# Two-layer mixer stack with top-two and expert-choice mixture-of-experts, 512 tokens

A Trainium2 kernel in Tile, and a series of changes to it. Each change is traced through the code, then its result is given.

The kernel keeps 512 tokens of width 1024 in the SBUF tile `res` and adds to it in turn a recurrent and pooling mixer (`phase_a`), a top-two mixture of 16 experts (`phase_b`), a second mixer with an S5 scan and a gated MLP (`phase_c`), and an expert-choice mixture (`phase_d`). Most large products run on TensorE as three matmuls over a high and low split (`mm3`), accumulating in PSUM tiles named `mm` (5 slots) and `tp` (3 slots). `route1` gives each token two experts, a rank inside each expert and a weight; `phase_b` computes 96 rows per expert and stores them in the DRAM tile `yd`, from which indirect DMAs indexed by `slot` gather rows that VectorE scales by `w` into `res`. Assignments of rank 96 and above carry weight `ow` instead and are handled by `overflow`. Weights stream through rings of tiles, and the dependencies recorded for each tile give semaphore waits.

## The inputs

The reference program's inputs, by name, type and shape:

~~~text
x: float32 [1, 512, 1024]
norm1_g: float32 [1, 1024]
w_in: float32 [1, 1024, 4608]
pool_w: float32 [1, 4, 128, 128]
pool_scale: float32 [1, 512]
conv_w: float32 [1, 4, 1024]
conv_b: float32 [1, 1024]
rg_w_r: float32 [1, 16, 64, 64]
rg_b_r: float32 [1, 1024]
rg_w_i: float32 [1, 16, 64, 64]
rg_b_i: float32 [1, 1024]
rg_lambda: float32 [1, 1024]
proj_a: float32 [1, 512, 1024]
proj_b: float32 [1, 1024, 1024]
w_out: float32 [1, 1024, 1024]
norm2_g: float32 [1, 1024]
router_group_w: float32 [1, 1024, 4]
router_group_b: float32 [1, 4]
router_expert_w: float32 [1, 1024, 16]
router_expert_b: float32 [1, 16]
exp_w_gate: float32 [1, 16, 1024, 512]
exp_w_up: float32 [1, 16, 1024, 512]
exp_w_down: float32 [1, 16, 512, 1024]
norm_f_g: float32 [1024]
norm1_g_2: float32 [1, 1024]
w_in_2: float32 [1, 1024, 3328]
b_gate_2: float32 [1, 2048]
gmlp_ln_g_2: float32 [1, 512]
gmlp_ln_b_2: float32 [1, 512]
gmlp_w_s_2: float32 [1, 8, 128, 128]
gmlp_b_s_2: float32 [1, 8, 128]
s5_lam_re_2: float32 [1, 2, 16, 64]
s5_lam_im_2: float32 [1, 2, 16, 64]
s5_log_dt_2: float32 [1, 2, 16]
s5_b_re_2: float32 [1, 2, 16, 64, 16]
s5_b_im_2: float32 [1, 2, 16, 64, 16]
s5_c_re_2: float32 [1, 2, 16, 16, 64]
s5_c_im_2: float32 [1, 2, 16, 16, 64]
s5_d_2: float32 [1, 16, 16]
s5_w_glu_2: float32 [1, 256, 256]
s5_b_glu_2: float32 [1, 256]
w_up_a_2: float32 [1, 512, 1024]
w_up_b_2: float32 [1, 256, 1024]
w_out_2: float32 [1, 1024, 1024]
norm2_g_2: float32 [1, 1024]
w_router_2: float32 [1, 1024, 16]
w_gate_2: float32 [1, 16, 1024, 2048]
w_up_2: float32 [1, 16, 1024, 2048]
w_down_2: float32 [1, 16, 2048, 1024]
final_g_2: float32 [1024]
~~~

## The kernel

This version passes the check below. Parts that the changes do not touch are left out, as marked.

~~~python
import math
from contextlib import ExitStack
import numpy as np
import concourse.bass as bass
import concourse.tile as tile
from concourse import mybir
F32 = mybir.dt.float32
F32R = mybir.dt.float32r
BF = mybir.dt.bfloat16
I32 = mybir.dt.int32
AF = mybir.ActivationFunctionType
OP = mybir.AluOpType
AX = mybir.AxisListType
PSUM = bass.MemoryType.PSUM
DRAM = bass.MemoryType.DRAM
EPS = 1e-6
T, D = 512, 1024
NT, ND = T // 128, D // 128
WINDOWS = (2, 4, 8, 16)
COLS = {}
_n = 0
for _name, _w in [("pool_scale", 4), ("conv_w", 32), ("conv_b", 8), ("rg_b_r", 8),
# ... lines 23 to 25 left out
NCOLS = _n
CST = {}
# ... lines 28 to 32 left out
NCST = _n
def col(t, c0, n=1):
    return t[:, c0:c0 + n]
NMM = 5
class K:
    def __init__(self, ctx, tc, A, dbg):
        self.ctx, self.tc, self.nc, self.A, self.dbg = ctx, tc, tc.nc, A, dbg
        nc = tc.nc
        self.consts = ctx.enter_context(tc.tile_pool(name="consts", bufs=1))
        ps = ctx.enter_context(tc.tile_pool(name="ps", bufs=1, space=PSUM))
        self.mm = lambda: ps.tile([128, 512], F32, name="mm", bufs=NMM)
        self.tp = lambda: ps.tile([128, 512], F32, name="tp", bufs=8 - NMM)
        self.cst = self.consts.tile([128, NCST], F32, name="cst")
        nc.gpsimd.dma_start(self.cst, A["cst"])
        self.colp = self.consts.tile([128, NCOLS], F32, name="colp")
        nc.gpsimd.dma_start(self.colp, A["colp"])
        self.ident = self.c("ident")
        self.beforeb = self.consts.tile([128, 128], BF, name="beforeb")
        nc.vector.tensor_copy(self.beforeb, self.c("before"))
        self.onesb = self.consts.tile([128, 128], BF, name="onesb")
        nc.vector.memset(self.onesb, 1.0)
        self.tokb = self.consts.tile([128, 2 * NT], BF, name="tokb")
        nc.vector.tensor_copy(self.tokb, self.c("tokid"))
    def c(self, name):
        o, w = CST[name]
        return self.cst[:, o:o + w]
    def p(self, name, i=0, n=1):
        o, _ = COLS[name]
        return self.colp[:, o + i:o + i + n]
    def dump(self, name, ap):
        if self.dbg is not None and name in self.dbg:
            self.nc.gpsimd.dma_start(self.dbg[name], ap)
    def mark(self, name):
        if self.dbg is not None:
            self.dbg["_marks"].append((name, self.nc.next_id()))
    def split(self, hi, lo, x, scale=None):
        nc = self.nc
        if scale is None:
            nc.scalar.activation(hi, x, AF.Copy)
            nc.vector.tensor_tensor(lo, x, hi.bitcast(F32), op=OP.subtract)
        else:
            nc.scalar.activation(hi, x, AF.Copy, scale=scale)
            nc.vector.scalar_tensor_tensor(lo, x, scale, hi.bitcast(F32), op0=OP.mult, op1=OP.subtract)
    def wsplit(self, pool, raw):
        n = raw.shape[1]
        hi = pool.tile([128, 1024], F32R, name="whi")
        lo = pool.tile([128, 1024], F32R, name="wlo")
        self.split(hi[:, :n], lo[:, :n], raw)
        return hi[:, :n], lo[:, :n]
    def mm3(self, ps, l, r, start, stop):
        nc = self.nc
        nc.tensor.matmul(ps, l[0], r[0], start=start, stop=False)
        nc.tensor.matmul(ps, l[0], r[1], start=False, stop=False)
        self.last = nc.tensor.matmul(ps, l[1], r[0], start=False, stop=stop)
    def pool(self, ctx, name, bufs=1, **kw):
        return ctx.enter_context(self.tc.tile_pool(name=name, bufs=bufs, reuse_waits="tile", **kw))
    def norm(self, pool, h, x, grow):
        nc = self.nc
        junk = pool.tile([128, D], BF, name="njunk", bufs=1)
        ss = pool.tile([128, 1], F32, name="nss", bufs=2)
        nc.scalar.activation(junk, x, AF.Square, accum_out=ss)
        r = self.rstd(pool, ss, D, 1)
        nc.vector.scalar_tensor_tensor(h, x, r, grow, op0=OP.mult, op1=OP.mult)
    def trans(self, h):
        for d0 in range(0, ND, 4):
            pt = self.tp().rearrange("p (d t) -> p d t", d=4)
            for d in range(4):
                self.nc.tensor.transpose(pt[:, d], h[:, (d0 + d) * 128:(d0 + d + 1) * 128], self.ident)
            yield d0, pt
    def rstd(self, pool, ss, n, w):
        nc = self.nc
        v = pool.tile([128, w], F32, name="rs_v", bufs=2)
        nc.vector.tensor_scalar(v, ss, 1.0 / n, EPS, op0=OP.mult, op1=OP.add)
        s = pool.tile([128, w], F32, name="rs_s", bufs=2)
        nc.scalar.activation(s, v, AF.Sqrt)
        r = pool.tile([128, w], F32, name="rs_r", bufs=2)
        nc.vector.reciprocal(r, s)
        q = pool.tile([128, w], F32, name="rs_q", bufs=2)
# ... lines 111 to 115 left out
def row(k, pool, name, n, parts=128):
    t = pool.tile([parts, n], F32, name="row_" + name, bufs=1)
    ap = k.A[name]
    k.nc.gpsimd.dma_start(t, bass.AP(tensor=ap.tensor, offset=ap.offset, ap=[[0, parts], [1, n]]))
    return t
class Pieces:
    def __init__(self, k, ring, name, n):
        self.k, self.ring, self.ap, self.n, self.i, self.half, self.cur = k, ring, k.A[name], n, 0, 0, None
    def __call__(self, n=1024):
        if self.half == 0:
            self.cur = self.ring.tile([128, 2048], F32, name="wpc")
            self.k.nc.sync.dma_start(self.cur, self.ap[self.i])
            self.i += 1
        o = self.half * 1024
        self.half ^= 1
        return self.cur[:, o:o + n]
def phase_a(k, pa, mrg, res):
    tc, nc, A = k.tc, k.nc, k.A
    with ExitStack() as ctx:
        hp = k.pool(ctx, "a_h")
        hThi = hp.tile([128, ND, T], F32R, name="hThi")
        hTlo = hp.tile([128, ND, T], F32R, name="hTlo")
        yphi = hp.tile([128, 4, T], F32R, name="yphi")
        yplo = hp.tile([128, 4, T], F32R, name="yplo")
        ylhi = hp.tile([128, ND, T], F32R, name="ylhi")
        yllo = hp.tile([128, ND, T], F32R, name="yllo")
        wh = k.pool(ctx, "a_wh", 3)
        with ExitStack() as c2:
# ... lines 144 to 148 left out
            for t in range(NT):
                h = xp.tile([128, D], F32, name="h")
# ... lines 151 to 154 left out
        def zmm():
            hi, lo = k.wsplit(wh, pa())
            pz = k.mm()
            for d in range(ND):
                s = slice(d * 128, (d + 1) * 128)
                k.mm3(pz, (hi[:, s], lo[:, s]), (hThi[:, d], hTlo[:, d]), d == 0, d == ND - 1)
            return pz
        jp = k.pool(ctx, "a_j", 2)
        with ExitStack() as c2:
            wp = k.pool(c2, "a_w", 2)
            swp = k.pool(c2, "a_sw", 1)
            W = lambda name: wp.tile([128, 16 + T], F32, name=name)
            def small(i, n):
                raw = wp.tile([128, 256], F32, name="swr")
                nc.sync.dma_start(raw[:, :n], A["sw"][:, i * 128:i * 128 + n])
                hi = wp.tile([128, 256], F32R, name="swhi")
                lo = wp.tile([128, 256], F32R, name="swlo")
                k.split(hi[:, :n], lo[:, :n], raw[:, :n])
                return hi, lo
            lam = k.p("rg_lambda", 0, 8)
            sp = {n: swp.tile([128, 8], F32, name=f"sp_{n}") for n in ("ab", "e", "z", "z2", "q", "m", "cl", "ncl")}
# ... lines 176 to 190 left out
            hbr = swp.tile([128, 16], F32, name="hbr")
            nc.vector.tensor_scalar(hbr, k.p("rg_b_r", 0, 16), 0.5, None, op0=OP.mult)
            def lru1(c):
# ... lines 194 to 202 left out
                xhi = wp.tile([128, T], F32R, name="zhi")
                xlo = wp.tile([128, T], F32R, name="zlo")
# ... lines 205 to 236 left out
            def pool1(g):
# ... lines 238 to 254 left out
                zhi = wp.tile([128, T], F32R, name="zhi")
                zlo = wp.tile([128, T], F32R, name="zlo")
                k.split(zhi, zlo, z)
                return zhi, zlo
            def pool2(g, zhi, zlo):
                hi, lo = small(g, 128)
                py = k.mm()
                k.mm3(py, (hi[:, :128], lo[:, :128]), (zhi, zlo), True, True)
                k.split(yphi[:, g], yplo[:, g], py, scale=k.p("pool_scale", g))
# ... lines 264 to 273 left out
        mhi = mp.tile([128, ND, T], F32R, name="mhi")
        mlo = mp.tile([128, ND, T], F32R, name="mlo")
        s5 = {}
        with ExitStack() as c2:
# ... lines 278 to 281 left out
            for j in range(ND):
                ths = []
                for i in range(2):
                    pg = zmm()
                    t_ = jp.tile([128, T], F32, name=f"tg{i}")
# ... lines 287 to 302 left out
    return mhi, mlo, s5
def out_proj(k, wh, pieces, mhi, mlo, res, done):
    nc = k.nc
    def add(t, n, po):
        r = res[:, t, n * 512:(n + 1) * 512]
        nc.vector.scalar_tensor_tensor(r, po, 0.5, r, op0=OP.mult, op1=OP.add)
    def mm(po, t, q, hl):
        for i in range(2):
            d, s = 2 * q + i, slice(i * 512, (i + 1) * 512)
            ts_ = slice(t * 128, (t + 1) * 128)
            k.mm3(po, (mhi[:, d, ts_], mlo[:, d, ts_]), (hl[0][:, s], hl[1][:, s]), d == 0, d == ND - 1)
# ... lines 314 to 327 left out
def logits(k, pool, h, rw, ne, lg, t):
    nc = k.nc
    hT = pool.tile([128, ND, 128], F32, name="nhT", bufs=1)
    for d0, pt in k.trans(h):
        (nc.vector.tensor_copy if d0 else nc.scalar.copy)(hT[:, d0:d0 + 4], pt)
    pl = k.tp()
    for d in range(ND):
        nc.tensor.matmul(pl[:, :ne], hT[:, d], rw[:, d], start=d == 0, stop=d == ND - 1)
    nc.vector.tensor_copy(lg[:, t], pl[:, :ne])
S5OFF = -2000
CAP1 = 96
NOVER = -(-(T - CAP1) // 128)
def route1(k, pool, keep, lg, brow):
# ... lines 341 to 344 left out
    new = lambda name, shape, dt=F32: pool.tile(shape, dt, name="r_" + name)
# ... lines 346 to 349 left out
    def first(x, mx, name):
        e = new("f_" + name + "e", [128, NT, 4])
        tt(e, x, bc(mx, 4), OP.is_equal)
        tt(e, e, desc, OP.mult)
        m = new("f_" + name + "m", [128, NT])
        red(m, e, OP.max)
        o = new("f_" + name + "o", [128, NT, 4])
        tt(o, e, bc(m, 4), OP.is_equal)
        return o
# ... lines 359 to 367 left out
    sm = new("sm", [128, NT, 4, 4])
    tt(sm, lg[:, :, 4:20].rearrange("p t (g e) -> p t g e", g=4), og.unsqueeze(3).to_broadcast([128, NT, 4, 4]), OP.mult)
    sel = new("sel", [128, NT, 4])
    red(sel, sm.rearrange("p t g e -> p t e g"), OP.add)
# ... lines 372 to 374 left out
    s2 = new("s2", [128, NT, 4])
    ts(s2, o1, -3.0e38)
    tt(s2, s2, sel, OP.add)
    red(v2, s2, OP.max)
    o2 = first(s2, v2, "b")
    d = new("d", [128, NT])
    tt(d, v2, v1, OP.subtract)
    nc.scalar.activation(d, d, AF.Exp)
    den = new("den", [128, NT])
    ts(den, d, 1.0, op0=OP.add)
    tt(den, den, gs, OP.mult)
    w = keep.tile([128, 2, NT], F32, name="w1")
    nc.vector.reciprocal(w[:, 0], den)
    tt(w[:, 1], w[:, 0], d, OP.mult)
    O = []
# ... lines 390 to 393 left out
    M = new("M", [128, NT, 16])
    tt(M, O[0], O[1], OP.add)
    Mb = new("Mb", [128, NT, 16], BF)
    nc.vector.tensor_copy(Mb, M)
    pr = k.tp()
    for t in range(NT + 1):
        o = pr[:, t * 16:(t + 1) * 16]
        for u in range(t):
            nc.tensor.matmul(o, k.onesb, Mb[:, u], start=u == 0, stop=u == t - 1 and t == NT)
        if t < NT:
            nc.tensor.matmul(o, k.beforeb, Mb[:, t], start=t == 0, stop=True)
    rank = new("rank", [128, NT + 1, 16])
    nc.vector.tensor_copy(rank, pr[:, :(NT + 1) * 16].rearrange("p (t e) -> p t e", e=16))
    cnt = keep.tile([128, 1], F32, name="cnt")
    red(cnt, rank[:, NT], OP.max)
    cnti = keep.tile([128, 1], I32, name="cnti")
    nc.vector.tensor_copy(cnti, cnt)
    rk = keep.tile([128, NT, 16], F32, name="rk")
    tt(rk, rank[:, 0:NT], M, OP.mult)
    tt(rk, rk, M, OP.add)
    ts(rk, rk, -1.0, op0=OP.add)
    slot = keep.tile([128, 2, NT], I32, name="slot")
    oslot = keep.tile([128, 2, NT], I32, name="oslot")
    ow = keep.tile([128, 2, NT], F32, name="ow")
    for i in range(2):
        x = new(f"sx{i}", [128, NT, 16])
        tt(x, rank[:, 0:NT], O[i], OP.mult)
        y = new(f"sy{i}", [128, NT])
# ... lines 422 to 424 left out
        red(z, x, OP.add)
        q = new(f"sq{i}", [128, NT])
        ts(q, y, CAP1 - 1.0, op0=OP.min)
        nc.vector.scalar_tensor_tensor(slot[:, i], z, float(CAP1), q, op0=OP.mult, op1=OP.add)
        ts(q, y, -float(CAP1), 0.0, op0=OP.add, op1=OP.max)
        nc.vector.scalar_tensor_tensor(oslot[:, i], z, float(NOVER * 128), q, op0=OP.mult, op1=OP.add)
        ts(q, y, CAP1 - 0.5, op0=OP.is_gt)
        tt(ow[:, i], w[:, i], q, OP.mult)
        tt(w[:, i], w[:, i], ow[:, i], OP.subtract)
    return w, rk, slot, ow, oslot, cnti
def phase_b(k, nextw, h2, h2d, yd, rk):
    tc, nc = k.tc, k.nc
    C = CAP1
    with ExitStack() as ctx:
        xp = k.pool(ctx, "b_x", 2)
        wh = k.pool(ctx, "b_wh", 3)
        def onehot(e, dt):
            oh = xp.tile([128, NT, C], dt, name="oh" + ("b" if dt == BF else "f"), bufs=2 if dt == BF else 1)
            for t in range(NT):
                nc.vector.tensor_scalar(oh[:, t], k.c("slots")[:, :C], rk[:, t, e:e + 1], None, op0=OP.is_equal)
            return oh
        def xsplit(pts, xh):
            for d0, pt in pts:
                k.split(xh[0][:, d0:d0 + 4], xh[1][:, d0:d0 + 4], pt)
            return xh
        def newx():
            return (xp.tile([128, ND, C], F32R, name="xhi"), xp.tile([128, ND, C], F32R, name="xlo"))
        def from_rows(e):
            oh = onehot(e, F32)
            xh = newx()
            for d0 in range(0, ND, 4):
                pt = k.tp()[:, :4 * C].rearrange("p (d c) -> p d c", d=4)
                for d in range(4):
                    for t in range(NT):
                        nc.tensor.matmul(pt[:, d], h2[t][:, (d0 + d) * 128:(d0 + d + 1) * 128], oh[:, t],
                                         start=t == 0, stop=t == NT - 1)
                k.split(xh[0][:, d0:d0 + 4], xh[1][:, d0:d0 + 4], pt)
            return xh
        def gather(e):
            oh = onehot(e, BF)
            pi = k.tp()
            for t in range(NT):
                nc.tensor.matmul(pi[:C, 0:2], oh[:, t], k.tokb[:, 2 * t:2 * t + 2], start=t == 0, stop=t == NT - 1)
            f = xp.tile([128, 1], F32, name="idf")
            nc.vector.tensor_reduce(f[:C], pi[:C, 0:2], axis=AX.X, op=OP.add)
            i = xp.tile([128, 1], I32, name="idx", bufs=4)
            nc.vector.tensor_copy(i[:C], f[:C])
            xg = xp.tile([128, D], F32, name="xg", bufs=3)
            nc.gpsimd.indirect_dma_start(out=xg[:C], out_offset=None, in_=h2d[:, :],
                                         in_offset=bass.IndirectOffsetOnAxis(ap=i[:C, :1], axis=0))
            return xg
        def from_dram(xg):
            xh = newx()
            for d0 in range(0, ND, 4):
                pt = k.tp()[:, :4 * C].rearrange("p (d c) -> p d c", d=4)
                for d in range(4):
                    nc.tensor.transpose(pt[:, d], xg[:C, (d0 + d) * 128:(d0 + d + 1) * 128], k.ident[:C, :C])
                k.split(xh[0][:, d0:d0 + 4], xh[1][:, d0:d0 + 4], pt)
            return xh
        nrows = 2
        def rows(e):
            return from_rows(e) if e < nrows else from_dram(xg.pop(e))
        def product(xh, raw):
            pg = k.mm()[:C]
            for q in range(4):
                hi, lo = k.wsplit(wh, raw[:, q * 1024:(q + 1) * 1024])
                for d in range(2):
                    dd = q * 2 + d
                    s = slice(d * 512, (d + 1) * 512)
                    k.mm3(pg, (xh[0][:, dd], xh[1][:, dd]), (hi[:, s], lo[:, s]), dd == 0, dd == ND - 1)
            return pg
        def turn(sg):
            pt = k.tp()[:, :4 * C].rearrange("p (d c) -> p d c", d=4)
            for d in range(4):
                nc.tensor.transpose(pt[:, d], sg[:C, d * 128:(d + 1) * 128], k.ident[:C, :C])
            hhi = xp.tile([128, 4, C], F32R, name="hhi")
            hlo = xp.tile([128, 4, C], F32R, name="hlo")
            k.split(hhi, hlo, pt)
            return hhi, hlo
        def down(e, hh):
            raw = nextw()
            py = [k.mm()[:C] for i in range(2)]
            for q in range(4):
                hi, lo = k.wsplit(wh, raw[:, q * 1024:(q + 1) * 1024])
                for n in range(2):
                    s = slice(n * 512, (n + 1) * 512)
                    k.mm3(py[n], (hh[0][:, q], hh[1][:, q]), (hi[:, s], lo[:, s]), q == 0, q == 3)
            y = xp.tile([128, D], F32, name="y", bufs=2)
            for n in range(2):
                nc.scalar.activation(y[:C, n * 512:(n + 1) * 512], py[n], AF.Copy)
            nc.gpsimd.dma_start(yd[e * C:(e + 1) * C, :], y[:C])
        xh, xg, sg, hh = {0: rows(0)}, {}, {}, {}
        for e in range(17):
            for f in ([nrows, nrows + 1] if e == 0 else [e + nrows + 1]):
                if f < 16:
                    xg[f] = gather(f)
            if e < 16:
                pg = product(xh[e], nextw())
            if e:
                hh[e - 1] = turn(sg.pop(e - 1))
            if e + 1 < 16:
                xh[e + 1] = rows(e + 1)
            if e < 16:
                pu = product(xh.pop(e), nextw())
                x = xp.tile([128, 512], F32, name="sg", bufs=2)
                nc.scalar.activation(x[:C], pg, AF.Silu)
                nc.vector.tensor_tensor(x[:C], x[:C], pu, op=OP.mult)
                sg[e] = x
            if e:
                down(e - 1, hh.pop(e - 1))
def overflow(k, res, rk, ow, oslot, cnti, h2d, dp):
    tc, nc, A = k.tc, k.nc, k.A
    NO = NOVER
    idxd = dp.tile([16 * NO * 128, 1], I32, name="idxd")
    yo = dp.tile([16 * NO * 128, D], F32, name="yo")
    with tc.tile_critical():
        n = nc.values_load(cnti[0:1, 0:1], min_val=0, max_val=T)
    with tc.If(n > CAP1):
        with tc.tile_pool(name="v", bufs=2) as p:
            for e in range(16):
                for st in range(NO):
                    oh = p.tile([128, NT, 128], BF, name="voh")
                    for t in range(NT):
                        nc.vector.tensor_scalar(oh[:, t], k.c("slots"), CAP1 + 128.0 * st, rk[:, t, e:e + 1],
                                                op0=OP.add, op1=OP.is_equal)
                    pi = k.tp()
                    for t in range(NT):
                        nc.tensor.matmul(pi[:, 0:2], oh[:, t], k.tokb[:, 2 * t:2 * t + 2], start=t == 0, stop=t == NT - 1)
                    f = p.tile([128, 1], F32, name="vf")
                    nc.vector.tensor_reduce(f, pi[:, 0:2], axis=AX.X, op=OP.add)
                    i = p.tile([128, 1], I32, name="vi")
                    nc.vector.tensor_copy(i, f)
                    o = (e * NO + st) * 128
                    nc.gpsimd.dma_start(idxd[o:o + 128, :], i)
            with tc.For_i(0, 16, 1) as e:
                ws = []
                for i in range(3):
                    w = p.tile([128, 4096], F32, name=f"vw{i}", bufs=1)
                    nc.gpsimd.dma_start(w, A["wb"][bass.ds(e * 3 + i, 1)].rearrange("a p n -> p (a n)"))
                    ws.append(w)
                for st in range(NO):
                    i = p.tile([128, 1], I32, name="vi2")
                    nc.gpsimd.dma_start(i, idxd[bass.ds(e * (NO * 128) + st * 128, 128), :])
                    xg = p.tile([128, D], F32, name="vx")
                    nc.gpsimd.indirect_dma_start(out=xg, out_offset=None, in_=h2d[:, :],
                                                 in_offset=bass.IndirectOffsetOnAxis(ap=i[:, :1], axis=0))
                    xT = p.tile([128, ND, 128], F32, name="vxT")
                    for q in range(2):
                        pt = k.tp().rearrange("p (d c) -> p d c", d=4)
                        for d in range(4):
                            nc.tensor.transpose(pt[:, d], xg[:, (q * 4 + d) * 128:(q * 4 + d + 1) * 128], k.ident)
                        nc.vector.tensor_copy(xT[:, q * 4:q * 4 + 4], pt)
                    pg = [k.mm() for i in range(2)]
                    for m in range(2):
                        for d in range(ND):
                            nc.tensor.matmul(pg[m], xT[:, d], ws[m][:, d * 512:(d + 1) * 512],
                                             start=d == 0, stop=d == ND - 1)
                    sg = p.tile([128, 512], F32, name="vsg")
# ... lines 583 to 587 left out
                    hT = p.tile([128, 4, 128], F32, name="vhT")
                    nc.vector.tensor_copy(hT, pt)
                    y = p.tile([128, D], F32, name="vy")
# ... lines 591 to 597 left out
            for t in range(NT):
                for i in range(2):
                    g = p.tile([128, D], F32, name="vg")
                    nc.gpsimd.indirect_dma_start(out=g, out_offset=None, in_=yo[:, :],
                                                 in_offset=bass.IndirectOffsetOnAxis(ap=oslot[:, i, t:t + 1], axis=0))
                    nc.vector.scalar_tensor_tensor(res[:, t], g, ow[:, i, t:t + 1], res[:, t], op0=OP.mult, op1=OP.add)
def rev(ap):
    a = [list(d) for d in ap.ap]
    st, n = a[-1]
    return bass.AP(tensor=ap.tensor, offset=ap.offset + st * (n - 1), ap=a[:-1] + [[-st, n]])
def s5_pre(k, ctx, dp, out):
    tc, nc, A = k.tc, k.nc, k.A
    if True:
        p = k.pool(ctx, "s5a", 1, side="right")
        p2 = k.pool(ctx, "s5b", 1, side="right")
        prm = p.tile([128, 3, 16], F32, name="prm")
        nc.gpsimd.dma_start(prm, A["s5p"].rearrange("p (a b) -> p a b", a=3))
        bcm = p.tile([128, 4, 16, 16], F32, name="bcm")
# ... lines 616 to 621 left out
        def new(shape=(128, 16)):
            cnt[0] += 1
            return p.tile(list(shape), F32, name=f"v{cnt[0]}")
        def cmul(o, a, b, t1, t2, neg_im=False):
            tt(t1, a[0], b[0], OP.mult)
            tt(t2, a[1], b[1], OP.mult)
            tt(o[0], t1, t2, OP.subtract)
            tt(t1, a[0], b[1], OP.mult)
            tt(t2, a[1], b[0], OP.mult)
            if neg_im:
                stt(o[1], t1, -1.0, t2, OP.mult, OP.subtract)
            else:
                tt(o[1], t1, t2, OP.add)
# ... lines 635 to 710 left out
        for d in range(2):
            ds_ = slice(d * 8, d * 8 + 8)
            tab = p2.tile([128, 3, 8, 64], F32, name="tab")
            R = [rev(tab[:, i]) if d else tab[:, i] for i in range(2)]
            def rs(q, a, b):
                return rev(q[:, :, 64 - b:64 - a]) if d else q[:, :, a:b]
# ... lines 717 to 727 left out
            o = dp.tile([128, 1536], F32, name=f"s5tab{d}")
# ... lines 729 to 731 left out
            oo = dp.tile([128, 2048], F32, name=f"s5o{d}")
            out["O", d] = oo
            oe = dp.tile([128, 2048], F32, name=f"s5e{d}")
            out["E", d] = oe
            v1, v2 = (q.rearrange("p a b -> p (a b)").rearrange("p (a b c) -> p a b c", a=2, b=8) for q in (q1, q2))
            for c in range(4):
                cs_ = slice(d * 8 + 2 * c, d * 8 + 2 * c + 2)
                E = p2.tile([128, 2, 2, 8, 16], F32, name="E")
                O = p2.tile([128, 2, 2, 8, 16], F32, name="O")
# ... lines 741 to 748 left out
def s5_turn(k, ctx, dp, out):
# ... lines 750 to 752 left out
    for d in range(2):
        E = p.tile([128, 8, 2, 128], F32, name=f"E{d}")
        nc.gpsimd.dma_start(E.rearrange("p a b c -> p (a b c)"), out["E", d])
        Es.append(E)
    cc = p.tile([128, 2, 16, 16], F32, name="cc")
    nc.gpsimd.dma_start(cc, A["s5bc"].rearrange("p (a b c) -> p a b c", a=4, b=16)[:, 2:4])
    cb = p.tile([128, 2, 16, 2, 16], F32, name="cb")
# ... lines 760 to 764 left out
    dd = p.tile([128, 16], F32, name="s5dd")
    nc.gpsimd.dma_start(dd, A["s5d"])
    def products():
        Ks = []
        for d in range(2):
            og = dp.tile([128, 2048], F32, name=f"s5g{d}")
            out["G", d] = og
            Kt = p.tile([128, 16, 16], F32, name=f"Kt{d}")
            pk = k.tp()[:, :256]
            for i in range(8):
                pt = k.tp()[:, :256].rearrange("p (r q) -> p r q", r=2)
                for ri in range(2):
                    nc.tensor.transpose(pt[:, ri], Es[d][:, i, ri], k.ident)
                    nc.tensor.matmul(pk[:, i * 32:i * 32 + 32], Es[d][:, i, ri],
                                     cb[:, ri, d * 8 + i].rearrange("p a b -> p (a b)"), start=ri == 0, stop=ri == 1)
                nc.scalar.copy(Es[d][:, i], pt)
            nc.gpsimd.dma_start(og, Es[d].rearrange("p a b c -> p (a b c)"))
            nc.scalar.copy(Kt.rearrange("p a b -> p (a b)"), pk)
            Ks.append(Kt)
        tt = lambda o, a, b, op: nc.gpsimd.tensor_tensor(o, a, b, op=op)
        z = p.tile([128, 16, 16], F32, name="kz")
        nc.gpsimd.memset(z, 0.0)
        nc.gpsimd.dma_start(z[112:128], Ks[1][0:16])
        tt(Ks[0], Ks[0], z, OP.add)
        o16 = k.c("diag16")
        tt(z, dd.unsqueeze(2).to_broadcast([128, 16, 16]), o16[:, None, :].to_broadcast([128, 16, 16]), OP.mult)
        tt(Ks[0], Ks[0], z, OP.add)
        kd = dp.tile([16, 16, 15, 16], F32, name="s5kd")
        with tc.high_priority(offset=-1500):
            for j in range(8):
                nc.gpsimd.dma_start(kd[:, :, 14 - j, :].rearrange("g h o -> h g o"), Ks[0][j * 16:(j + 1) * 16])
                if j:
                    nc.gpsimd.dma_start(kd[:, :, 7 - j, :].rearrange("g h o -> h g o"), Ks[1][j * 16:(j + 1) * 16])
        out["K"] = kd
    return products
def phase_c(k, pc, res, s5, mrg):
    tc, nc, A = k.tc, k.nc, k.A
    tt = lambda o, a, b, op: nc.vector.tensor_tensor(o, a, b, op=op)
    with ExitStack() as ctx:
        hp = k.pool(ctx, "c_h")
        hThi = hp.tile([128, ND, T], F32R, name="hThi")
        hTlo = hp.tile([128, ND, T], F32R, name="hTlo")
        brbhi = hp.tile([128, 2, T], F32R, name="brbhi")
        brblo = hp.tile([128, 2, T], F32R, name="brblo")
        wh = k.pool(ctx, "c_wh", 3)
        uvp = k.pool(ctx, "c_uv")
        sd = k.dram.tile([T, 256], F32, name="sd")
        sps = k.tp
        def tmm(pz, t, d, hl, s, start, stop):
            ts_ = slice(t * 128, (t + 1) * 128)
            k.mm3(pz, (hThi[:, d, ts_], hTlo[:, d, ts_]), (hl[0][:, s], hl[1][:, s]), start, stop)
        with ExitStack() as c2:
# ... lines 817 to 820 left out
            for t in range(NT):
                k.norm(xp, res[:, t], res[:, t], gf)
                h = xp.tile([128, D], F32, name="h")
# ... lines 824 to 830 left out
                stm = xp.tile([128, 256], F32, name="stm")
# ... lines 832 to 836 left out
        for nm in "vu":
            x = uvp.tile([128, NT, 512], F32, name=nm)
# ... lines 839 to 849 left out
        with ExitStack() as c2:
            sp_ = k.pool(c2, "c_s")
            S = sp_.tile([64, 8, 256], F32, name="S")
            nc.gpsimd.dma_start(S.rearrange("c j f -> c (j f)"), sd.rearrange("(c j) f -> c (j f)", j=8))
            S2 = sp_.tile([64, 16, 8, 16], F32, name="S2")
            nc.vector.tensor_copy(S2.rearrange("c g j h -> c j g h"), S.rearrange("c j (g h) -> c j g h", h=16))
            U = sp_.tile([128, 16, 64], F32, name="U")
# ... lines 857 to 863 left out
            for d in range(2):
                G = sp_.tile([128, 8, 2, 128], F32, name="GO", bufs=2)
                nc.gpsimd.dma_start(G.rearrange("p a b c -> p (a b c)"), s5["G", d])
                tab = sp_.tile([128, 3, 512], F32, name="tab")
# ... lines 868 to 873 left out
                V = [x.rearrange("p a b -> p (a b)") for x in pv]
                Rr, Ri = tab[:, 0], tab[:, 1]
                a1, a2, W0, W1 = (sp_.tile([128, 512], F32, name=f"w{i}") for i in range(4))
# ... lines 877 to 885 left out
                x = [sp_.tile([128, 8, 65], F32, name=f"X{d}{i}") for i in range(2)]
# ... lines 887 to 898 left out
            for d in range(2):
                O = sp_.tile([128, 8, 2, 128], F32, name="GO", bufs=2)
                nc.gpsimd.dma_start(O.rearrange("p a b c -> p (a b c)"), s5["O", d])
                Os.append(O)
            Yt = sp_.tile([128, 16, 64], F32, name="Yt")
            for par in range(2):
                Tt = sp_.tile([128, 8, 128], F32, name="Tt")
# ... lines 906 to 919 left out
            Y = sp_.tile([64, 8, 16, 16], F32, name="S")
# ... lines 921 to 927 left out
            yT = sp_.tile([128, 2, T], F32, name="yT")
            yhi = sp_.tile([128, 2, T], F32R, name="yhi")
            ylo = sp_.tile([128, 2, T], F32R, name="ylo")
# ... lines 931 to 937 left out
            gr = sp_.tile([128, 512], F32, name="gr")
            nc.gpsimd.dma_start(gr, A["wglu"])
            ghi = sp_.tile([128, 512], F32R, name="ghi")
            glo = sp_.tile([128, 512], F32R, name="glo")
            k.split(ghi, glo, gr)
            hb = sp_.tile([128, 2], F32, name="hb")
            nc.vector.tensor_scalar(hb, k.p("s5_b_glu_2", 0, 2), 0.5, None, op0=OP.mult)
            for q in range(2):
# ... lines 946 to 949 left out
                tg = sp_.tile([128, T], F32, name="w0")
# ... lines 951 to 954 left out
        mhi = mp.tile([128, ND, T], F32R, name="mhi")
        mlo = mp.tile([128, ND, T], F32R, name="mlo")
        brp = k.pool(ctx, "c_br")
        brahi = brp.tile([128, 4, T], F32R, name="brahi")
        bralo = brp.tile([128, 4, T], F32R, name="bralo")
        jp = k.pool(ctx, "c_j", 2)
        k.mark("C gmlp")
        with ExitStack() as c2:
            gp = k.pool(c2, "c_g")
            lgr, lbr = row(k, gp, "gmlp_ln_g_2", 512), row(k, gp, "gmlp_ln_b_2", 512)
            bs = gp.tile([128, 8], F32, name="bs")
            nc.gpsimd.dma_start(bs, A["bs"])
            wsr = gp.tile([128, 1024], F32, name="wsr")
            nc.gpsimd.dma_start(wsr, A["ws"])
            wshi = gp.tile([128, 1024], F32R, name="wshi")
            wslo = gp.tile([128, 1024], F32R, name="wslo")
            k.split(wshi, wslo, wsr)
            vhi = gp.tile([128, NT, 512], F32R, name="vhi")
            vlo = gp.tile([128, NT, 512], F32R, name="vlo")
            st6 = gp.tile([128, NT, 6], F32, name="st6")
            mv = gp.tile([128, NT, 2], F32, name="mv")
# ... lines 976 to 998 left out
        hb = jp.tile([128, 16], F32, name="hbg", bufs=1)
        nc.vector.tensor_scalar(hb, k.p("b_gate_2", 0, 16), 0.5, None, op0=OP.mult)
        for j in range(ND):
            ths = []
            for i in range(2):
# ... lines 1004 to 1008 left out
                t_ = jp.tile([128, T], F32, name=f"tg{i}", bufs=3)
# ... lines 1010 to 1024 left out
def route2(k, pool, keep, lg):
# ... lines 1026 to 1029 left out
    new = lambda name, shape, dt=F32: pool.tile(shape, dt, name="q_" + name)
# ... lines 1031 to 1038 left out
    prob = keep.tile([128, NT, 16], F32, name="prob")
# ... lines 1040 to 1066 left out
    pos = keep.tile([16, T], BF, name="pos")
# ... lines 1068 to 1071 left out
    posT = keep.tile([128, NT, 16], F32, name="posT")
    nc.vector.tensor_copy(posT, pt[:, :NT * 16].rearrange("p (t e) -> p t e", t=NT))
    return prob, pos, posT
def phase_d(k, nextw, res, h3, prob, pos, posT):
    tc, nc = k.tc, k.nc
    with ExitStack() as ctx:
        xp = k.pool(ctx, "d_x", 2)
        sel = xp.tile([16, 16, 128], BF, name="sel", bufs=1)
        nc.vector.tensor_copy(sel, k.ident[0:16, 0:16].unsqueeze(2).to_broadcast([16, 16, 128]))
        slot, slots = k.c("slot64"), k.c("slots")[:, 0:64]
        def fetch(e):
            oh = xp.tile([128, NT, 64], F32, name="oh", bufs=1)
            for t in range(NT):
                nc.vector.tensor_scalar(oh[:, t], slots, posT[:, t, e:e + 1], None, op0=OP.is_equal)
            xT = xp.tile([128, ND, 64], F32, name="xT")
# ... lines 1087 to 1093 left out
            pe = xp.tile([128, T], F32, name="pe")
            nc.vector.tensor_scalar(pe, pp, slot, None, op0=OP.is_equal)
            return xT, pe
        def combine(e, pe, y):
            for t in range(NT):
                for h in range(2):
                    s = slice(h * 64, (h + 1) * 64)
                    pc = k.tp()
                    nc.tensor.matmul(pc, pe[s, t * 128:(t + 1) * 128], y[s], start=True, stop=True)
                    r = res[:, t, h * 512:(h + 1) * 512]
                    nc.vector.scalar_tensor_tensor(r, pc, prob[:, t, e:e + 1], r, op0=OP.mult, op1=OP.add)
        nxt = fetch(0)
        late = None
        for e in range(16):
            xT, pe = nxt
            hT = xp.tile([128, 16, 64], F32, name="hT")
            for i in range(2):
                pgu = []
                for gu in range(2):
                    pg = k.mm()
                    for b in range(2):
                        raw = nextw()
                        for d in range(4):
                            for h in range(2):
# ... lines 1118 to 1121 left out
                sg = xp.tile([128, 512], F32, name="sg")
# ... lines 1123 to 1126 left out
                if i == 1 and e < 15:
                    nxt = fetch(e + 1)
                pt = k.tp().rearrange("p (b h c) -> p b h c", b=4, h=2)
                for b in range(4):
                    nc.tensor.transpose(pt[:, b].rearrange("p h c -> p (h c)"), sg[:, b * 128:(b + 1) * 128], k.ident)
                for h in range(2):
                    o = (2 * i + h) * 4
                    nc.scalar.copy(hT[:, o:o + 4], pt[:, :, h])
            py = k.mm()
            for b in range(4):
                raw = nextw()
                for d in range(4):
                    for h in range(2):
                        nc.tensor.matmul(py[h * 64:(h + 1) * 64], hT[:, b * 4 + d],
                                         raw[:, (d * 2 + h) * 512:(d * 2 + h + 1) * 512],
                                         start=b == 0 and d == 0, stop=b == 3 and d == 3)
            y = xp.tile([128, 512], F32, name="y")
            nc.scalar.copy(y, py)
            late = (e, pe, y)
        combine(*late)
def build(tc, A, out, dbg=None):
    nc = tc.nc
    with ExitStack() as ctx:
        k = K(ctx, tc, A, dbg)
        dram = k.dram = ctx.enter_context(tc.tile_pool(name="dram", bufs=1, space=DRAM))
        h2d = dram.tile([T, D], F32, name="h2d")
        yd = dram.tile([16 * CAP1, D], F32, name="yd")
        res = k.pool(ctx, "res").tile([128, NT, D], F32, name="res")
        rctx = ctx.enter_context(ExitStack())
        pring = k.pool(rctx, "pring", 2, side="right")
        pa, pc = Pieces(k, pring, "wa", None), Pieces(k, pring, "wc", None)
        mctx = ExitStack()
        def mrg():
            return k.pool(mctx, "mrg", side="right")
        mhi, mlo, s5 = phase_a(k, pa, mrg, res)
        with ExitStack() as bctx:
            ring = k.pool(bctx, "ringb", 3)
            keep = k.pool(bctx, "b_keep")
            hp2 = k.pool(bctx, "b_h2")
            h2 = [hp2.tile([128, D], F32, name=f"h2_{t}") for t in range(NT)]
            order = [0, 1] + [i for e in range(1, 16) for i in (3 * e, 3 * e + 1, 3 * e - 1)] + [47]
            nb = [0]
            with ExitStack() as c2:
                k.mark("A out")
                rp = k.pool(c2, "b_r")
                grow = row(k, rp, "norm2_g", D)
                brow = row(k, rp, "rb", 20)
                rw = rp.tile([128, ND, 20], F32, name="rw")
                nc.gpsimd.dma_start(rw, A["rw"].rearrange("p (d e) -> p d e", d=ND))
                lg = rp.tile([128, NT, 20], F32, name="lg")
                def done(t):
                    k.norm(rp, h2[t], res[:, t], grow)
                    nc.gpsimd.dma_start(h2d[t * 128:(t + 1) * 128, :], h2[t])
                    logits(k, rp, h2[t], rw, 20, lg, t)
                wh = k.pool(c2, "b_owh", 4)
                products = s5_turn(k, c2, dram, s5)
                out_proj(k, wh, pa, mhi, mlo, res, done)
                k.dump("x1", res)
                mctx.close()
                k.mark("S5 turn")
                products()
                k.mark("B route")
                w, rk, slot, ow, oslot, cnti = route1(k, rp, keep, lg, brow)
            with ExitStack() as c2:
                ring2 = k.pool(c2, "ringb2", 2, side="right")
                def nextw():
                    i = nb[0]
                    nb[0] += 1
                    t = (ring if i % 5 < 3 else ring2).tile([128, 4096], F32, name="wblk")
                    nc.sync.dma_start(t, A["wb"][order[i]])
                    return t
                k.mark("B experts")
                phase_b(k, nextw, h2, h2d, yd, rk)
            with ExitStack() as c2:
                k.mark("B comb")
                ep = k.pool(c2, "b_e", 8)
                for t in range(NT):
                    for i in range(2):
                        g = ep.tile([128, D], F32, name="g")
                        nc.gpsimd.indirect_dma_start(
                            out=g, out_offset=None, in_=yd[:, :],
                            in_offset=bass.IndirectOffsetOnAxis(ap=slot[:, i, t:t + 1], axis=0))
                        nc.vector.scalar_tensor_tensor(res[:, t], g, w[:, i, t:t + 1], res[:, t],
                                                       op0=OP.mult, op1=OP.add)
            k.mark("B over")
            overflow(k, res, rk, ow, oslot, cnti, h2d, dram)
        k.dump("x2", res)
        mctx = ExitStack()
        mhi, mlo = phase_c(k, pc, res, s5, mrg)
        with ExitStack() as dctx:
            ring = k.pool(dctx, "ringd", 3)
            keep = k.pool(dctx, "d_keep")
            hp3 = k.pool(dctx, "d_h3")
            h3 = [hp3.tile([128, D], F32, name=f"h3_{t}") for t in range(NT)]
            nd = [0]
            with ExitStack() as c2:
                k.mark("C out")
                rp = k.pool(c2, "d_r")
                grow = row(k, rp, "norm2_g_2", D)
                rw = rp.tile([128, ND, 16], F32, name="rw")
                nc.gpsimd.dma_start(rw, A["rw2"].rearrange("p (d e) -> p d e", d=ND))
                lg = rp.tile([128, NT, 16], F32, name="lg")
                def done(t):
                    k.norm(rp, h3[t], res[:, t], grow)
                    logits(k, rp, h3[t], rw, 16, lg, t)
                wh = k.pool(c2, "d_owh", 4)
                out_proj(k, wh, pc, mhi, mlo, res, done)
                k.dump("x3", res)
                mctx.close()
                rctx.close()
                k.mark("D route")
                prob, pos, posT = route2(k, rp, keep, lg)
            with ExitStack() as c2:
                ring2 = k.pool(c2, "ringd2", 5, side="right")
                def nextd():
                    i = nd[0]
                    nd[0] += 1
                    t = (ring if i % 8 < 3 else ring2).tile([128, 4096], F32, name="wblk")
                    nc.sync.dma_start(t, A["wd"][i])
                    return t
                k.mark("D experts")
                phase_d(k, nextd, res, h3, prob, pos, posT)
        k.dump("x4", res)
        with ExitStack() as c2:
            k.mark("final")
            fp = k.pool(c2, "f", 2)
            grow = row(k, fp, "final_g_2", D)
            for t in range(NT):
                o = fp.tile([128, D], F32, name="o")
                k.norm(fp, o, res[:, t], grow)
                nc.sync.dma_start(out[t * 128:(t + 1) * 128, :], o)
def ws_pack(w):
    return w.reshape(-1, 128, 128).transpose(1, 0, 2).reshape(128, -1)
def wide_pack(w):
    return w.reshape(-1, 128, w.shape[1]).transpose(1, 0, 2).reshape(128, -1)
def wide_pieces(w):
    return [wide_pack(w[q * 256:(q + 1) * 256, n * 512:(n + 1) * 512]) for n in range(2) for q in range(4)]
def pieces(ps):
    o = np.zeros((-(-len(ps) // 2), 128, 2048), np.float32)
    for i, a in enumerate(ps):
        o[i // 2, :, i % 2 * 1024:i % 2 * 1024 + a.shape[1]] = a
    return o
def pack(inp):
# ... lines 1270 to 1318 left out
    ar["s5d"] = np.tile(f["s5_d_2"][0].T, (8, 1))
# ... lines 1320 to 1350 left out
def kernel(**inputs):
# ... lines 1352 to 1355 left out
    for name, a in pack(inputs).items():
        arrays[f"in_{name}_dram"] = a
        args[name] = nc.dram_tensor(f"in_{name}_dram", a.shape, mybir.dt.from_np(a.dtype), kind="ExternalInput").ap()
    out = nc.dram_tensor("out_0_dram", (T, D), F32, kind="ExternalOutput").ap()
# ... lines 1360 to 1364 left out
~~~

## The check

Each version is built for the chip and then run in the instruction-level simulator with its race detector on. The run must end, and the outputs must be finite and agree with the reference within bounds. A version can fail by a data race (a PSUM bank conflict among them), a semaphore race, a deadlock, NaN or inf, wrong values, a read of memory that it has not written, or a refusal by the build. The simulator fills memory that was never written with NaN and refuses most reads of bytes that still belong to an earlier tile. Tile gives a tile its slot at its first write; tiles of one tag take their slots in the order in which the code first writes them, while other ready work may be reordered; a deadlock over slots is found when the kernel is built.

## Change 1, to the kernel above

~~~diff
--- before.py
+++ after.py
@@ -509,6 +509,8 @@
                 for n in range(2):
                     s = slice(n * 512, (n + 1) * 512)
                     k.mm3(py[n], (hh[0][:, q], hh[1][:, q]), (hi[:, s], lo[:, s]), q == 0, q == 3)
+            if e == 15:
+                return py
             y = xp.tile([128, D], F32, name="y", bufs=2)
             for n in range(2):
                 nc.scalar.activation(y[:C, n * 512:(n + 1) * 512], py[n], AF.Copy)
~~~

The change makes `down` return its two `py` tiles for expert 15 right after the matmuls, skipping the copy into `y` and the store to `yd`. Two things are to be checked: whether every row of `yd` that the gathers through `slot` read has been written, and whether the `mm` slots held by the returned `py` tiles are released for later `k.mm()` tiles.

`yd` is handed to `phase_b` alone, and one line there fills it: `nc.gpsimd.dma_start(yd[e * C:(e + 1) * C, :], y[:C])`, with C = 96. For experts 0 to 14 it stores rows 0 to 1439. The call for expert 15, made in trip e = 16, now leaves at `return py`, so rows 1440 to 1535 of the `[16 * CAP1, D]` tile are never written. `slot[:, i]` is `z` times 96 plus a rank of at most 95, so an assignment to expert 15 names exactly those rows. The 512 tokens make 1024 assignments over 16 experts, 64 each on average. The "B comb" gathers therefore fetch NaN-filled rows of `yd`, and the `scalar_tensor_tensor` after each would carry them into `res[:, t]`.

As for the slots, `py` takes two of the five `mm` slots, and each tile is written by 12 matmuls. The caller drops the returned list, so those matmuls are the only accesses. A tile's release waits for its accesses alone, so both slots come free. The unwritten rows decide.

Verdict: it produces NaN or inf.

Result: the version produced NaN or inf.

~~~text
NonfiniteError: yd_74 has 9216 nan elements, 7.03125% of the runs that the gather moves
~~~

## Change 2, to the kernel above

This one passes the check and is taken as given; a later change starts from it.

~~~diff
--- before.py
+++ after.py
@@ -513,6 +513,22 @@
             for n in range(2):
                 nc.scalar.activation(y[:C, n * 512:(n + 1) * 512], py[n], AF.Copy)
             nc.gpsimd.dma_start(yd[e * C:(e + 1) * C, :], y[:C])
+        def gathered():
+            for t in range(NT):
+                for i in range(2):
+                    g = xp.tile([128, D], F32, name="xg", bufs=3)
+                    nc.gpsimd.indirect_dma_start(
+                        out=g, out_offset=None, in_=yd[:, :],
+                        in_offset=bass.IndirectOffsetOnAxis(ap=slot[:, i, t:t + 1], axis=0))
+                    nc.vector.scalar_tensor_tensor(res[:, t], g, w[:, i, t:t + 1], res[:, t], op0=OP.mult, op1=OP.add)
+        def turned(e):
+            oh = onehot(e, F32)
+            pt = k.tp()[:C]
+            for t in range(NT):
+                nc.tensor.transpose(pt[:, t * 128:(t + 1) * 128], oh[:, t], k.ident)
+            pe = xp.tile([128, T], F32R, name="pel", bufs=1)
+            nc.scalar.activation(pe[:C], pt, AF.Copy)
+            return pe[:C]
         xh, xg, sg, hh = {0: rows(0)}, {}, {}, {}
         for e in range(17):
             for f in ([nrows, nrows + 1] if e == 0 else [e + nrows + 1]):
~~~

## Change 3, on top of change 2

~~~diff
--- before.py
+++ after.py
@@ -415,6 +415,8 @@
     slot = keep.tile([128, 2, NT], I32, name="slot")
     oslot = keep.tile([128, 2, NT], I32, name="oslot")
     ow = keep.tile([128, 2, NT], F32, name="ow")
+    wl = keep.tile([128, NT], F32, name="wl")
+    nc.vector.memset(wl, 0.0)
     for i in range(2):
         x = new(f"sx{i}", [128, NT, 16])
         tt(x, rank[:, 0:NT], O[i], OP.mult)
@@ -425,14 +427,19 @@
         red(z, x, OP.add)
         q = new(f"sq{i}", [128, NT])
         ts(q, y, CAP1 - 1.0, op0=OP.min)
-        nc.vector.scalar_tensor_tensor(slot[:, i], z, float(CAP1), q, op0=OP.mult, op1=OP.add)
+        nc.vector.scalar_tensor_tensor(q, z, float(CAP1), q, op0=OP.mult, op1=OP.add)
+        ts(slot[:, i], q, 15.0 * CAP1 - 1.0, op0=OP.min)
         ts(q, y, -float(CAP1), 0.0, op0=OP.add, op1=OP.max)
         nc.vector.scalar_tensor_tensor(oslot[:, i], z, float(NOVER * 128), q, op0=OP.mult, op1=OP.add)
         ts(q, y, CAP1 - 0.5, op0=OP.is_gt)
         tt(ow[:, i], w[:, i], q, OP.mult)
         tt(w[:, i], w[:, i], ow[:, i], OP.subtract)
-    return w, rk, slot, ow, oslot, cnti
-def phase_b(k, nextw, h2, h2d, yd, rk):
+        ts(q, z, 14.5, op0=OP.is_gt)
+        tt(q, q, w[:, i], OP.mult)
+        tt(w[:, i], w[:, i], q, OP.subtract)
+        tt(wl, wl, q, OP.add)
+    return w, wl, rk, slot, ow, oslot, cnti
+def phase_b(k, nextw, res, h2, h2d, yd, rk, w, wl, slot):
     tc, nc = k.tc, k.nc
     C = CAP1
     with ExitStack() as ctx:
@@ -509,6 +516,8 @@
                 for n in range(2):
                     s = slice(n * 512, (n + 1) * 512)
                     k.mm3(py[n], (hh[0][:, q], hh[1][:, q]), (hi[:, s], lo[:, s]), q == 0, q == 3)
+            if e == 15:
+                return py
             y = xp.tile([128, D], F32, name="y", bufs=2)
             for n in range(2):
                 nc.scalar.activation(y[:C, n * 512:(n + 1) * 512], py[n], AF.Copy)
@@ -546,8 +555,24 @@
                 nc.scalar.activation(x[:C], pg, AF.Silu)
                 nc.vector.tensor_tensor(x[:C], x[:C], pu, op=OP.mult)
                 sg[e] = x
+            if e == 13:
+                pel = turned(15)
             if e:
-                down(e - 1, hh.pop(e - 1))
+                py = down(e - 1, hh.pop(e - 1))
+            if e == 15:
+                gathered()
+        k.mark("B last")
+        yhi, ylo = wh.tile([128, D], F32R, name="whi"), wh.tile([128, D], F32R, name="wlo")
+        for n in range(2):
+            s = slice(n * 512, (n + 1) * 512)
+            k.split(yhi[:C, s], ylo[:C, s], py[n])
+        for t in range(NT):
+            for n in range(2):
+                s = slice(n * 512, (n + 1) * 512)
+                pc = k.mm()
+                nc.tensor.matmul(pc, pel[:, t * 128:(t + 1) * 128], yhi[:C, s], start=True, stop=False)
+                nc.tensor.matmul(pc, pel[:, t * 128:(t + 1) * 128], ylo[:C, s], start=False, stop=True)
+                nc.vector.scalar_tensor_tensor(res[:, t, s], pc, wl[:, t:t + 1], res[:, t, s], op0=OP.mult, op1=OP.add)
 def overflow(k, res, rk, ow, oslot, cnti, h2d, dp):
     tc, nc, A = k.tc, k.nc, k.A
     NO = NOVER
@@ -1166,7 +1191,7 @@
         k = K(ctx, tc, A, dbg)
         dram = k.dram = ctx.enter_context(tc.tile_pool(name="dram", bufs=1, space=DRAM))
         h2d = dram.tile([T, D], F32, name="h2d")
-        yd = dram.tile([16 * CAP1, D], F32, name="yd")
+        yd = dram.tile([15 * CAP1, D], F32, name="yd")
         res = k.pool(ctx, "res").tile([128, NT, D], F32, name="res")
         rctx = ctx.enter_context(ExitStack())
         pring = k.pool(rctx, "pring", 2, side="right")
@@ -1202,7 +1227,7 @@
                 k.mark("S5 turn")
                 products()
                 k.mark("B route")
-                w, rk, slot, ow, oslot, cnti = route1(k, rp, keep, lg, brow)
+                w, wl, rk, slot, ow, oslot, cnti = route1(k, rp, keep, lg, brow)
             with ExitStack() as c2:
                 ring2 = k.pool(c2, "ringb2", 2, side="right")
                 def nextw():
@@ -1212,18 +1237,7 @@
                     nc.sync.dma_start(t, A["wb"][order[i]])
                     return t
                 k.mark("B experts")
-                phase_b(k, nextw, h2, h2d, yd, rk)
-            with ExitStack() as c2:
-                k.mark("B comb")
-                ep = k.pool(c2, "b_e", 8)
-                for t in range(NT):
-                    for i in range(2):
-                        g = ep.tile([128, D], F32, name="g")
-                        nc.gpsimd.indirect_dma_start(
-                            out=g, out_offset=None, in_=yd[:, :],
-                            in_offset=bass.IndirectOffsetOnAxis(ap=slot[:, i, t:t + 1], axis=0))
-                        nc.vector.scalar_tensor_tensor(res[:, t], g, w[:, i, t:t + 1], res[:, t],
-                                                       op0=OP.mult, op1=OP.add)
+                phase_b(k, nextw, res, h2, h2d, yd, rk, w, wl, slot)
             k.mark("B over")
             overflow(k, res, rk, ow, oslot, cnti, h2d, dram)
         k.dump("x2", res)
~~~

The change keeps expert 15's output out of `yd`, adds it to `res` by matmuls with `pel` weighted by `wl`, and moves the other experts' gathers into `phase_b`. Two things are to be checked: whether every `yd` row that `gathered` reads is written before that read, and whether each expert-15 assignment counts exactly once across `w`, `wl` and `ow`.

`gathered()` is called in trip e = 15, after `py = down(e - 1, hh.pop(e - 1))` has traced expert 14's store. By then 15 stores of 96 full rows cover rows 0 to 1439, all of the shortened `yd`, and the cap keeps `slot` at 1439 or below. Each gather names `yd[:, :]`, so it depends on all 15 stores. The Trainium skill's DMA page says a reader must wait for the earlier DMA's completion semaphore, and the recorded dependency generates that wait.

`ow` is subtracted from `w` first, so `w` is already 0 for ranks above 95. Then `ts(q, z, 14.5, op0=OP.is_gt)` gives 1 only for expert 15; the masked weight leaves `w` exactly 0 and joins the zeroed `wl`. An expert-15 assignment thus has weight in `wl` for ranks 0 to 95, in `ow` beyond, and 0 in `w`, where `gathered` adds 0 times the finite row 1439. `pel` holds a 1 at row rank, column token, so the final matmuls pick that token's row of `yhi` plus `ylo`, scaled by `wl`. Each assignment counts once.

Verdict: it passes the check.

Result: the version passed the check.

## Change 4, to the kernel above

~~~diff
--- before.py
+++ after.py
@@ -425,7 +425,8 @@
         red(z, x, OP.add)
         q = new(f"sq{i}", [128, NT])
         ts(q, y, CAP1 - 1.0, op0=OP.min)
-        nc.vector.scalar_tensor_tensor(slot[:, i], z, float(CAP1), q, op0=OP.mult, op1=OP.add)
+        nc.vector.scalar_tensor_tensor(q, z, float(CAP1), q, op0=OP.mult, op1=OP.add)
+        ts(slot[:, i], q, 15.0 * CAP1 - 1.0, op0=OP.min)
         ts(q, y, -float(CAP1), 0.0, op0=OP.add, op1=OP.max)
         nc.vector.scalar_tensor_tensor(oslot[:, i], z, float(NOVER * 128), q, op0=OP.mult, op1=OP.add)
         ts(q, y, CAP1 - 0.5, op0=OP.is_gt)
~~~

The change computes the row index into `q` first and then writes `slot[:, i]` as that index capped at `15.0 * CAP1 - 1.0`. Two things are to be checked: whether every `slot` entry used with a nonzero `w` names the `yd` row holding that token's expert output, and whether `q` holds the intended value at each later use after being overwritten in place.

`q` first holds `min(y, 95)`, and the new line makes it the row index, `z` times 96 plus that rank, from 0 to 1535. `down` still stores all 16 experts, so expert 15's outputs lie in rows 1440 to 1535 of `yd`. The cap `15.0 * CAP1 - 1.0` is 1439. Indices for experts 0 to 14 pass unchanged, but every index for expert 15 becomes 1439, the last row of expert 14's block. `w` is not altered to match: `tt(w[:, i], w[:, i], ow[:, i], OP.subtract)` clears it only where the rank exceeds 95.5. For each lower-ranked expert-15 assignment, "B comb" therefore adds the full weight times a row of expert 14 to `res[:, t]`, and the right row is never read.

The reuse of `q` is harmless. `ts(q, y, -float(CAP1), 0.0, op0=OP.add, op1=OP.max)` and `ts(q, y, CAP1 - 0.5, op0=OP.is_gt)` each rebuild it from `y`, so `oslot` and `ow` are unchanged. Row 1439 is written and finite, so the tokens routed to expert 15 reach `out` with wrong numbers, not NaN.

Verdict: it gives wrong values.

Result: the version gave wrong values.

~~~text
output 0 (1, 512, 1024): relative error 1.614e-01 (under 2e-2 is asked for); farthest at (0, 80, 668): -15.741476058959961 for 0.791986346244812
~~~
